# A change to a kernel

A Trainium2 kernel in Tile. Each change is traced through the code before it is run; then its result is given, and at the end why.

## The inputs

From the reference program:

~~~python
D_MODEL = 1024
BATCH = 1
SEQ = 512
DEPTH = 1
CHUNK = 64
D_RNN = 1280
H_RNN = 16
RNN_BLOCK = D_RNN // H_RNN
CONV_A = 4
LRU_C = 8.0
H_ATT = 16
HEAD_DIM = 64
D_ATT = H_ATT * HEAD_DIM
Q_BLOCK = 128
D_FF = 3 * D_MODEL
CONV_F = 3
N_BRANCH = 2
D_IN = 2 * D_RNN + 3 * D_ATT + H_ATT + N_BRANCH * D_MODEL
RMS_EPS = 1e-6
kernel_name = "hybrid_rglru_forgetting_attn_convffn_block"
_drawn_inputs = setup_inputs
def setup_inputs(seed: int = 0) -> dict:
    key = jax.random.key(seed)
    ks = jax.random.split(key, 24)
    f32 = jnp.float32
    nrm = lambda k, shape, fan_in: jax.random.normal(k, shape, f32) * (fan_in ** -0.5)
    gain = lambda k: 1.0 + 0.05 * jax.random.normal(k, (DEPTH, D_MODEL), f32)
    small = lambda k, shape: 0.01 * jax.random.normal(k, shape, f32)
    u = jax.random.uniform(ks[9], (DEPTH, D_RNN), f32, 0.9, 0.999)
    a0 = u ** (1.0 / LRU_C)
    lru_lambda = jnp.log(a0) - jnp.log1p(-a0)
    return {
        "x": jax.random.normal(ks[0], (BATCH, SEQ, D_MODEL), f32),
        "mix_norm_pre": gain(ks[1]),
        "mix_norm_post": gain(ks[2]),
        "w_in": nrm(ks[3], (DEPTH, D_MODEL, D_IN), D_MODEL),
        "conv_a_w": nrm(ks[4], (DEPTH, CONV_A, D_RNN), CONV_A),
        "conv_a_b": small(ks[5], (DEPTH, D_RNN)),
        "w_rg_a": nrm(ks[6], (DEPTH, H_RNN, RNN_BLOCK, RNN_BLOCK), RNN_BLOCK),
        "b_rg_a": small(ks[7], (DEPTH, D_RNN)),
        "w_rg_x": nrm(ks[8], (DEPTH, H_RNN, RNN_BLOCK, RNN_BLOCK), RNN_BLOCK),
        "b_rg_x": small(ks[10], (DEPTH, D_RNN)),
        "lru_lambda": lru_lambda,
        "b_forget": jax.random.uniform(ks[11], (DEPTH, H_ATT), f32, 1.0, 4.0),
        "b_merge": small(ks[12], (DEPTH, N_BRANCH, D_MODEL)),
        "w_proj_a": nrm(ks[13], (DEPTH, D_RNN, D_MODEL), D_RNN),
        "w_proj_b": nrm(ks[14], (DEPTH, D_ATT, D_MODEL), D_ATT),
        "w_out": nrm(ks[15], (DEPTH, D_MODEL, D_MODEL), D_MODEL),
        "ffn_norm_pre": gain(ks[16]),
        "ffn_norm_post": gain(ks[17]),
        "w_up": nrm(ks[18], (DEPTH, D_MODEL, 2 * D_FF), D_MODEL),
        "conv_f_w": nrm(ks[19], (DEPTH, CONV_F, 2 * D_FF), CONV_F),
        "conv_f_b": small(ks[20], (DEPTH, 2 * D_FF)),
        "w_down": nrm(ks[21], (DEPTH, D_FF, D_MODEL), D_FF),
    }
def setup_inputs(seed=0):
    import zlib
    import numpy as np
    out = dict(_drawn_inputs(seed))
    spreads = {}
    factors = {'b_rg_a': 40.017, 'b_rg_x': 24.726, 'b_merge': 8.0, 'conv_f_b': 6.921}
    for name, (base, spread) in spreads.items():
        noise = np.random.default_rng([zlib.crc32(name.encode()), seed]).standard_normal(out[name].shape)
        drawn = base * np.exp(spread * noise) if base else spread * noise
        out[name] = __import__('jax').numpy.asarray(drawn.astype(out[name].dtype))
    for name, factor in factors.items():
        out[name] = (out[name] * factor).astype(out[name].dtype)
    return out
~~~

## The kernel

This version passes the check below. Parts that the changes do not touch are left out, as marked.

~~~python
from contextlib import ExitStack
import concourse.bass as bass
import concourse.tile as tile
from concourse import mybir
from concourse.masks import make_identity
from concourse._compat import with_exitstack
F32 = mybir.dt.float32
F32R = mybir.dt.float32r
AF = mybir.ActivationFunctionType
ALU = mybir.AluOpType
AX = mybir.AxisListType
PSUM = bass.MemoryType.PSUM
P = 128
S = 512
D = 1024
KD = D // P
NT = S // P
DR = 1280
TR = DR // P
RB = 80
DF = 3072
JF = DF // P
H = 16
HD = 64
EPS = 1e-6
NEG = -1e30
O_XA, O_GA, O_Q, O_K, O_V, O_F, O_MA, O_MB = 0, 1280, 2560, 3584, 4608, 5632, 5648, 6672
C_CAW, C_CAB, C_BA, C_BX, C_LAM = 0, 40, 50, 60, 70
C_CFW, C_CFB, C_MA, C_MB, C_BF = 80, 224, 272, 280, 288
NC = 289
def rg_halo():
    out = []
    for t in range(TR):
        b0, b1 = (P * t) // RB, (P * t + P - 1) // RB
        runs = []
        if b0 * RB < P * t:
            runs.append((b0 * RB, P * t))
        if (b1 + 1) * RB > P * (t + 1):
            runs.append((P * (t + 1), (b1 + 1) * RB))
        out.append(runs)
    return out
PA_ORDER = [(e, 0) for e in range(3)] + [(e, 1) for e in range(3)] + [(e, i) for e in range(3, KD) for i in range(2)]
HALO = rg_halo()
HROWS = [sum(b - a for a, b in runs) for runs in HALO]
@with_exitstack
def kernel_body(
    ctx: ExitStack,
    tc: tile.TileContext,
    x: bass.AP,
# ... lines 50 to 59 left out
):
    nc = tc.nc
    act, dve, pool, pe = nc.scalar, nc.vector, nc.gpsimd, nc.tensor
    cpool = ctx.enter_context(tc.tile_pool(name="consts", bufs=1))
    wpool = ctx.enter_context(tc.tile_pool(name="weights", bufs=4))
    pspool = ctx.enter_context(tc.tile_pool(name="psum", bufs=8, space=PSUM))
    small = ctx.enter_context(tc.tile_pool(name="small", bufs=4))
    def bank(name):
        return pspool.tile([P, 512], F32, tag="ps", name=name)
    xv = x.rearrange("(t p) d -> p t d", p=P)
    ov = out.rearrange("(t p) d -> p t d", p=P)
    HALVES = (slice(0, 512), slice(512, 1024))
    ident = cpool.tile([P, P], F32, name="ident")
    make_identity(nc, ident)
    epst = cpool.tile([P, 1], F32, name="epst")
    pool.memset(epst, EPS)
    cpt = cpool.tile([P, NC], F32, name="cpt")
    def col(c):
        return cpt[:, c : c + 1]
    class Split:
        def __init__(self, src, shape, name, pl=None):
            n = 1
            for d in shape:
                n *= d
            self.shape = shape
            pl = pl or wpool
            self.raw = wpool.tile([P, n], F32, tag="raw", name=f"raw_{name}", padded_shape=[P, 1024])
            self.wh = pl.tile([P, n], F32R, tag="wh", name=f"wh_{name}", padded_shape=[P, 1024])
            self.wl = pl.tile([P, n], F32R, tag="wl", name=f"wl_{name}", padded_shape=[P, 1024])
            nc.sync.dma_start(self.shaped(self.raw), src)
        def shaped(self, a):
            return a if len(self.shape) == 1 else a.rearrange("p (a b) -> p a b", a=self.shape[0])
        def hi(self):
            act.copy(self.wh, self.raw)
        def lo(self, engine):
            engine.tensor_tensor(out=self.wl, in0=self.raw, in1=self.wh.bitcast(F32), op=ALU.subtract)
        def parts(self):
            return self.shaped(self.wh), self.shaped(self.wl)
    def cols(w, c0):
        return w[:, c0 : c0 + P].rearrange("(k p) e -> p k e", p=P), (KD, P)
    def rows(w, k):
        return w[k * P : (k + 1) * P, :], (D,)
    order = [(f"xa{t}", *cols(w_in, O_XA + t * P)) for t in range(TR)]
    order += [(f"ga{t}", *cols(w_in, O_GA + t * P)) for t in range(TR)]
    for e, i in PA_ORDER:
        if True:
            src = w_pa[i * 640 : (i + 1) * 640, e * P : (e + 1) * P]
            order.append((f"pa{e}_{i}", src.rearrange("(k p) e -> p k e", p=P), (5, P)))
# ... lines 108 to 124 left out
    order += [(f"dn{k}", *rows(w_down, k)) for k in range(JF)]
    where = {name: i for i, (name, _, _) in enumerate(order)}
    ready, emitted, special = {}, [0], {}
    def fetch(i):
        while emitted[0] <= min(i, len(order) - 1):
            n, src, shape = order[emitted[0]]
            w = Split(src, shape, n, special.get(n))
            w.hi()
            w.lo(dve)
            ready[n] = w.parts()
            emitted[0] += 1
    def unit(name, ahead=2):
        i = where[name]
        fetch(i + ahead)
        return ready.pop(name)
    def mm3(dst, ah, al, bh, bl, first, last):
        pe.matmul(dst, ah, bh, start=first, stop=False)
        pe.matmul(dst, ah, bl, start=False, stop=False)
        pe.matmul(dst, al, bh, start=False, stop=last)
    def project(dst, unit, ah, al, lo=0, hi=S):
        wh, wl = unit
        for k in range(KD):
            mm3(dst[:, lo:hi], wh[:, k], wl[:, k], ah[:, k, lo:hi], al[:, k, lo:hi], k == 0, k == KD - 1)
    def rstd_of(ss, name):
        sd = small.tile([P, 1], F32, tag="sd", name=f"sd_{name}")
        act.activation(out=sd, in_=ss, func=AF.Sqrt, bias=epst, scale=1.0 / D)
        rs = small.tile([P, 1], F32, tag="rs", name=f"rs_{name}")
        dve.reciprocal(rs, sd)
        return rs
    def turn_block(xn, t, g, name):
        pt = bank(f"tr_{name}_{t}_{g}")
        for i in range(4):
            k = 4 * g + i
            pe.transpose(pt[:, i * P : (i + 1) * P], xn[:, k * P : (k + 1) * P], ident)
        return pt.rearrange("p (a b) -> p a b", a=4)
    def turned_hi(pv, t, g, ah):
        return act.copy(ah[:, 4 * g : 4 * g + 4, t * P : (t + 1) * P], pv)
    def turned_lo(pv, t, g, ah, al):
        dst = (slice(None), slice(4 * g, 4 * g + 4), slice(t * P, (t + 1) * P))
        return dve.tensor_tensor(out=al[dst], in0=pv, in1=ah[dst].bitcast(F32), op=ALU.subtract)
    def to_channels(xn, t, ah, al, name):
        for g in range(2):
            pv = turn_block(xn, t, g, name)
            turned_hi(pv, t, g, ah)
            turned_lo(pv, t, g, ah, al)
    def log1p_exp_neg(z, shape, pl, name):
        n = shape[1]
        def tl(tag):
            return pl.tile(shape, F32, tag=f"lp_{tag}", name=f"lp_{tag}_{name}", bufs=1)
        y = tl("y")
        dve.scalar_tensor_tensor(out=y, in0=z, scalar=-1.0, in1=z, op0=ALU.mult, op1=ALU.max)
        act.activation(out=y, in_=y, func=AF.Exp, scale=-1.0)
        d = tl("d")
        dve.tensor_scalar(out=d, in0=y, scalar1=2.0, scalar2=None, op0=ALU.add)
        dve.reciprocal(d, d)
        s = tl("s")
        dve.tensor_tensor(out=s, in0=y, in1=d, op=ALU.mult)
        dve.tensor_tensor(out=d, in0=s, in1=s, op=ALU.mult)
        dve.tensor_scalar(out=y, in0=d, scalar1=1.0 / 17.0, scalar2=None, op0=ALU.mult)
        for c in (15, 13, 11, 9, 7, 5, 3):
            dve.scalar_tensor_tensor(out=y, in0=y, scalar=1.0 / c, in1=d, op0=ALU.add, op1=ALU.mult)
        dve.scalar_tensor_tensor(out=s, in0=y, scalar=1.0, in1=s, op0=ALU.add, op1=ALU.mult)
        return s
    mstk = ExitStack()
    gstk = ExitStack()
    yastk = ExitStack()
    hpool = mstk.enter_context(tc.tile_pool(name="hT", bufs=1))
    hh = hpool.tile([P, KD, S], F32R, name="hh")
    hl = hpool.tile([P, KD, S], F32R, name="hl")
    sp4 = cpool.tile([P, TR], F32, name="sp4")
    sp8 = cpool.tile([P, TR], F32, name="sp8")
    hb = cpool.tile([P, 2 * KD], F32, name="hb")
    with ExitStack() as rg:
        rt, ixt, tt = {}, {}, {}
        last_act = [None]
        def ga_proj(t):
            pg = bank(f"ga{t}")
            project(pg, unit(f"ga{t}"), hh, hl)
            return pg
        with ExitStack() as r0:
            xpool = r0.enter_context(tc.tile_pool(name="xc", bufs=6, side="right", reuse_waits="tile"))
            gwpool = r0.enter_context(tc.tile_pool(name="rgw", bufs=2, side="right", reuse_waits="tile"))
            xc, xh, xl = {}, {}, {}
            def conv_a(t, ps):
                xc[t] = xpool.tile([P, S], F32, tag="xc", name=f"xc{t}")
                xh[t] = xpool.tile([P, S], F32R, tag="xh", name=f"xh{t}")
                xl[t] = xpool.tile([P, S], F32R, tag="xl", name=f"xl{t}")
                act.activation(out=xc[t], in_=ps, func=AF.Identity, scale=col(C_CAW + 4 * t + 3), bias=col(C_CAB + t))
                for j in (2, 1, 0):
                    s = 3 - j
                    dve.scalar_tensor_tensor(
                        out=xc[t][:, s:], in0=ps[:, : S - s], scalar=col(C_CAW + 4 * t + j),
                        in1=xc[t][:, s:], op0=ALU.mult, op1=ALU.add)
            def split_a(t):
                act.copy(xh[t], xc[t])
                dve.tensor_tensor(out=xl[t], in0=xc[t], in1=xh[t].bitcast(F32), op=ALU.subtract)
            gw = {}
            def gate_prep(t):
                n = HROWS[t]
                raw = gwpool.tile([P, 4, P], F32, tag="graw", name=f"graw{t}")
                gh = gwpool.tile([P, 4, P], F32R, tag="gh", name=f"gh{t}")
                gl = gwpool.tile([P, 4, P], F32R, tag="gl", name=f"gl{t}")
# ... lines 227 to 231 left out
                th = gwpool.tile([P, S], F32R, tag="halo_h", name=f"halo_h{t}")
# ... lines 233 to 237 left out
                else:
                    tl = gwpool.tile([P, S], F32R, tag="halo_l", name=f"halo_l{t}", bufs=1)
# ... lines 240 to 246 left out
            def gate_mm(t):
                n = HROWS[t]
                gh, gl, th, tl = gw.pop(t)
                pgs = [bank(f"gate{t}_{g}") for g in range(2)]
                for g, pg in enumerate(pgs):
                    mm3(pg, gh[:, g], gl[:, g], xh[t], xl[t], True, False)
                    if tl is None:
                        pe.matmul(pg, gh[: 3 * n, 2 + g], th[: 3 * n], start=False, stop=True)
                    else:
                        mm3(pg, gh[:n, 2 + g], gl[:n, 2 + g], th[:n], tl[:n], False, True)
                return pgs
            def gate_act(t, pgs):
                rt[t] = rpool.tile([P, S], F32, tag="r", name=f"r{t}")
                ixt[t] = rpool.tile([P, S], F32, tag="ix", name=f"ix{t}")
                tt[t] = rpool.tile([P, S], F32, tag="tt", name=f"tt{t}")
                act.activation(out=rt[t], in_=pgs[0], func=AF.Sigmoid, bias=col(C_BA + t))
                yield
                act.activation(out=ixt[t], in_=pgs[1], func=AF.Sigmoid, bias=col(C_BX + t))
                last_act[0] = act.activation(out=tt[t], in_=rt[t], func=AF.Tanh, scale=sp4[:, t : t + 1])
                pool.tensor_tensor(out=ixt[t], in0=ixt[t], in1=xc[t], op=ALU.mult)
            NF = 4
            with tc.tile_pool(name="pre", bufs=2, reuse_waits="tile") as pre:
# ... lines 269 to 271 left out
                warm = small.tile([P, 1], F32, name="warm", bufs=1)
                gone = pre.tile([1, D + P], F32, name="gone", bufs=1)
# ... lines 274 to 276 left out
                xts = [pre.tile([P, D], F32, tag="xt", name=f"xt{t}", bufs=NT) for t in range(NT)]
# ... lines 278 to 291 left out
                for i in range(2):
                    pe.matmul(pgain[i], gone[:, D:], gone[:, 512 * i : 512 * i + 512], start=True, stop=True)
                xns, rss, ptr, lasts = {}, {}, {}, [None, None]
                def sumsq(t):
                    xns[t] = pre.tile([P, D], F32, tag="xn", name=f"xn{t}")
                    s2 = small.tile([P, 2], F32, tag="s2", name=f"s2_p{t}")
                    for i, c in enumerate(HALVES):
                        act.activation(out=xns[t][:, c], in_=xts[t][:, c], func=AF.Square, accum_out=s2[:, i : i + 1])
                    ss = small.tile([P, 1], F32, tag="ss", name=f"ss_p{t}")
                    dve.tensor_tensor(out=ss, in0=s2[:, 0:1], in1=s2[:, 1:2], op=ALU.add)
                    rss[t] = rstd_of(ss, f"p{t}")
                def scaled(t, g):
                    c = HALVES[g]
                    dve.scalar_tensor_tensor(out=xns[t][:, c], in0=xts[t][:, c], scalar=rss[t], in1=pgain[g],
                                             op0=ALU.mult, op1=ALU.mult)
                def turn(t, g):
                    ptr[t, g] = turn_block(xns[t], t, g, "p")
                def evac_hi(t, g):
                    lasts[0] = turned_hi(ptr[t, g], t, g, hh)
                def evac_lo(t, g):
                    lasts[1] = turned_lo(ptr[t, g], t, g, hh, hl)
                def half(i, lo, hi):
                    wh, wl = us[i].parts()
                    ps = pss[i][:, lo:hi]
                    for k in range(KD):
                        pe.matmul(ps, wh[:, k], hh[:, k, lo:hi], start=k == 0, stop=False)
                        pe.matmul(ps, wh[:, k], hl[:, k, lo:hi], start=False, stop=False)
                    for k in range(KD):
                        pe.matmul(ps, wl[:, k], hh[:, k, lo:hi], start=False, stop=k == KD - 1)
                sumsq(0)
                scaled(0, 0)
                turn(0, 0)
                scaled(0, 1)
                turn(0, 1)
                sumsq(1)
                scaled(1, 0)
                turn(1, 0)
                evac_hi(0, 0)
                evac_lo(0, 0)
                scaled(1, 1)
                turn(1, 1)
                us[0].hi()
                us[0].lo(pool)
                evac_hi(1, 0)
                evac_lo(1, 0)
                evac_hi(0, 1)
                evac_lo(0, 1)
                evac_hi(1, 1)
                evac_lo(1, 1)
                half(0, 0, 256)
                us[1].hi()
                us[1].lo(pool)
                sumsq(2)
                scaled(2, 0)
                scaled(2, 1)
                us[2].hi()
                us[2].lo(pool)
                sumsq(3)
                scaled(3, 0)
                scaled(3, 1)
                us[3].hi()
                us[3].lo(pool)
                half(1, 0, 256)
                for t in (2, 3):
                    for g in range(2):
                        turn(t, g)
                        evac_hi(t, g)
                        evac_lo(t, g)
# ... lines 360 to 364 left out
                for i in lasts:
                    after.enter_context(tc.issue_after(i.ins))
                lm = pre.tile([P, TR], F32, name="lm", bufs=1)
                lam = cpt[:, C_LAM : C_LAM + TR]
# ... lines 369 to 384 left out
            rpool = rg.enter_context(tc.tile_pool(name="rgate", bufs=TR, reuse_waits="tile"))
# ... lines 386 to 403 left out
        yapool = yastk.enter_context(tc.tile_pool(name="ya", bufs=1, side="right", reuse_waits="tile"))
        yh = yapool.tile([P, TR, S], F32R, name="yh")
        yl = yapool.tile([P, TR, S], F32R, name="yl")
        gpool = rg.enter_context(tc.tile_pool(name="gelu", bufs=3, reuse_waits="tile"))
        def batch(ops):
            with tc.issue_after(last_act[0].ins):
                for op in ops:
                    last_act[0] = op()
        def rg_exp(t):
            return lambda: act.activation(out=rt[t], in_=rt[t], func=AF.Exp, scale=sp8[:, t : t + 1])
        def rg_sqrt(t):
            return lambda: act.activation(out=tt[t], in_=tt[t], func=AF.Sqrt)
        def inflow(t):
            i = dve.scalar_tensor_tensor(out=tt[t], in0=rt[t], scalar=1.0, in1=tt[t], op0=ALU.add, op1=ALU.mult)
            pool.tensor_tensor(out=tt[t], in0=tt[t], in1=ixt[t], op=ALU.mult)
            return i
        def scan(t):
            dve.tensor_tensor_scan(out=ixt[t], data0=rt[t], data1=tt[t], initial=0.0, op0=ALU.mult, op1=ALU.add)
        def gate_out(t):
            gl = gpool.tile([P, S], F32, tag="gelu", name=f"gelu{t}")
            if t == 0:
                batch([lambda: act.activation(out=gl, in_=gas[t], func=AF.Gelu_apprx_tanh)])
            else:
                act.activation(out=gl, in_=gas[t], func=AF.Gelu_apprx_tanh)
            dve.tensor_tensor(out=gl, in0=gl, in1=ixt[t], op=ALU.mult)
            act.copy(yh[:, t], gl)
            dve.tensor_tensor(out=yl[:, t], in0=gl, in1=yh[:, t].bitcast(F32), op=ALU.subtract)
        for t in range(4, TR):
# ... lines 432 to 434 left out
            elif t == 5:
                batch([rg_sqrt(i) for i in range(TR)])
                for i in range(TR):
                    behind = inflow(i)
                fetch(where["ga8"])
                with tc.issue_after(behind.ins):
                    for i in range(TR):
                        scan(i)
            elif t == 6:
                for i in range(4):
                    gate_out(i)
            elif t >= 7:
                gate_out(t - 3)
        gate_out(TR - 3)
        gate_out(TR - 2)
        gate_out(TR - 1)
    papool = mstk.enter_context(tc.tile_pool(name="pa", bufs=1, reuse_waits="tile"))
    pa = papool.tile([P, KD, S], F32, name="pa")
# ... lines 453 to 463 left out
    vpool = mstk.enter_context(tc.tile_pool(name="vy", bufs=9, reuse_waits="tile"))
    vt, yb = {}, {}
    cnpool = mstk.enter_context(tc.tile_pool(name="cn", bufs=1, reuse_waits="tile"))
    tgpool = mstk.enter_context(tc.tile_pool(name="tg", bufs=3, reuse_waits="tile"))
    cnh = cnpool.tile([H, S], F32R, name="cnh", bufs=1)
    cnl = cnpool.tile([H, S], F32R, name="cnl", bufs=1)
    with tc.tile_pool(name="forget", bufs=1, reuse_waits="tile") as fp:
        fr = fp.tile([P, KD, H], F32, name="fr")
        nc.sync.dma_start(fr, w_in[:, O_F : O_F + H].rearrange("(k p) e -> p k e", p=P))
        fw = fp.tile([P, KD, 48], F32R, name="fw")
        pool.memset(fw[:, :, H:32].bitcast(F32), 0.0)
        act.copy(fw[:, :, 0:H], fr)
        dve.tensor_tensor(out=fw[:, :, 32:48], in0=fr, in1=fw[:, :, 0:H].bitcast(F32), op=ALU.subtract)
# ... lines 477 to 480 left out
        z = fp.tile([H, S], F32, name="z")
# ... lines 482 to 486 left out
        ones = fp.tile([H, S], F32, name="ones")
        pool.memset(ones, 1.0)
        cum = fp.tile([H, S], F32, name="cum")
        dve.tensor_tensor_scan(out=cum, data0=ones, data1=z, initial=0.0, op0=ALU.mult, op1=ALU.add)
        act.activation(out=cnh, in_=cum, func=AF.Copy, scale=-1.0)
        dve.scalar_tensor_tensor(out=cnl, in0=cum, scalar=-1.0, in1=cnh.bitcast(F32), op0=ALU.mult, op1=ALU.subtract)
    for c in range(2):
        prs = range(4 * c, 4 * c + 4)
        for p in prs:
            vt[p] = vpool.tile([P, NT, 4, HD], F32R, tag="vy", name=f"v{p}")
        pv = [bank(f"v{c}_{t}") for t in range(NT)]
        for u in range(4):
            wh, wl = unit(f"v{c}_{u}")
            for t in range(NT):
                tok = slice(t * P, (t + 1) * P)
                for i in range(2):
                    k = 2 * u + i
                    pe.matmul(pv[t], hh[:, k, tok], wh[:, i], start=k == 0, stop=False)
                    pe.matmul(pv[t], hh[:, k, tok], wl[:, i], start=False, stop=False)
                    pe.matmul(pv[t], hl[:, k, tok], wh[:, i], start=False, stop=k == KD - 1)
        for t in range(NT):
            pvv = pv[t].rearrange("p (q j d) -> p q j d", q=4, j=2)
            for q, p in enumerate(prs):
                vh = vt[p][:, t, 0:4:3, :]
                act.copy(vh, pvv[:, q])
                dve.tensor_tensor(out=vt[p][:, t, 1:3, :], in0=pvv[:, q], in1=vh.bitcast(F32), op=ALU.subtract)
    def gate_tile(e, which):
        c = 0 if which == "ma" else KD
        pg = bank(f"{which}{e}")
        project(pg, unit(f"{which}{e}"), hh, hl)
        tg = tgpool.tile([P, S], F32, tag="tg", name=f"tg_{which}{e}")
        act.activation(out=tg, in_=pg, func=AF.Tanh, scale=0.5, bias=hb[:, c + e : c + e + 1])
        return tg
    with ExitStack() as at:
        apool = at.enter_context(tc.tile_pool(name="attn", bufs=2, reuse_waits="tile"))
        identr = apool.tile([P, P], F32R, name="identr", bufs=1)
        dve.tensor_copy(identr, ident)
        maskf = apool.tile([P, P], F32, name="maskf", bufs=1)
        pool.memset(maskf, 0.0)
        pool.affine_select(
            out=maskf, in_=maskf, compare_op=ALU.is_ge, fill=NEG, base=0,
            pattern=[[-1, P]], channel_multiplier=1)
        maskr = apool.tile([P, P], F32R, name="maskr", bufs=1)
        dve.tensor_copy(maskr, maskf)
        X2 = [apool.tile([66, S], F32R, name=f"X2_{i}", bufs=1) for i in range(2)]
        for t_ in X2:
            pool.memset(t_[64:66].bitcast(F32), 8.0)
        nx2 = [0]
        def prep_alloc(p):
            res = []
            for h in (2 * p, 2 * p + 1):
                X1 = apool.tile([P, S], F32R, tag="X1", name=f"X1_{h}", bufs=3)
                Y1 = apool.tile([P, S], F32R, tag="Y1", name=f"Y1_{h}", bufs=3)
                Y2 = apool.tile([66, S], F32R, tag="Y2", name=f"Y2_{h}", bufs=3)
                nc.gpsimd.dma_start(Y2[64:65], cnh[h : h + 1])
                nc.gpsimd.dma_start(Y2[65:66], cnl[h : h + 1])
                res.append((X1, X2[h % 2], Y1, Y2))
            return res
        def prep_q(p, pq, ops):
            for j in range(2):
                r = slice(HD * j, HD * (j + 1))
                X1, x2, _, _ = ops[j]
                act.copy(X1[0:64], pq[r])
                dve.tensor_tensor(out=X1[64:128], in0=pq[r], in1=X1[0:64].bitcast(F32), op=ALU.subtract)
                pool.tensor_copy(x2[0:64], X1[0:64].bitcast(F32))
        def prep_k(p, pk, ops):
            for j in range(2):
                r = slice(HD * j, HD * (j + 1))
                _, _, Y1, Y2 = ops[j]
                act.copy(Y1[0:64], pk[r])
                dve.tensor_tensor(out=Y2[0:64], in0=pk[r], in1=Y1[0:64].bitcast(F32), op=ALU.subtract)
                pool.tensor_copy(Y1[64:128], Y1[0:64].bitcast(F32))
        PTO = [0, 512, 1024, 896]
        PO = [0, 128, 384, 768]
        def scores(p, ops):
            res = []
            for j in range(2):
                h = 2 * p + j
                X1, x2, Y1, Y2 = ops[j]
                b02, b1, b3 = bank(f"s{h}a"), bank(f"s{h}b"), bank(f"s{h}c")
                reg = [b02[:, 0:128], b1[:, 0:256], b02[:, 128:512], b3]
                Pt = apool.tile([P, 1280], F32, tag="P", name=f"P{h}")
                mx = small.tile([P, NT], F32, tag="mx", name=f"mx{h}")
                sm = small.tile([P, NT], F32, tag="sm", name=f"sm{h}")
                for bs in ((3,), (2, 0), (1,)):
                    for b in bs:
                        w = P * (b + 1)
                        q = slice(b * P, (b + 1) * P)
                        pe.matmul(reg[b], X1[:, q], Y1[:, 0:w], start=True, stop=False)
                        pe.matmul(reg[b], x2[:, q], Y2[:, 0:w], start=False, stop=False)
                        pe.matmul(reg[b][:, b * P : w], identr, maskr, start=False, stop=True)
                    for b in bs:
                        dve.reduce_max(mx[:, b : b + 1], reg[b], axis=AX.X)
                dve.tensor_scalar(out=mx, in0=mx, scalar1=-0.125, scalar2=None, op0=ALU.mult)
                for b in (3, 2, 0, 1):
                    w = P * (b + 1)
                    act.activation(out=Pt[:, PO[b] : PO[b] + w], in_=reg[b], func=AF.Exp,
                                   bias=mx[:, b : b + 1], scale=0.125, accum_out=sm[:, b : b + 1])
                res.append((Pt, sm))
            return res
        def normalise(pts):
            for Pt, sm in pts:
                dve.reciprocal(sm, sm)
                for b in (3, 2, 0, 1):
                    w = P * (b + 1)
                    dve.tensor_scalar(out=Pt[:, PO[b] : PO[b] + w], in0=Pt[:, PO[b] : PO[b] + w],
                                      scalar1=sm[:, b : b + 1], scalar2=None, op0=ALU.mult)
        def pt(p, pts):
            res = []
            for j in range(2):
                h = 2 * p + j
                Pt = pts[j][0]
                th = apool.tile([P, 1280], F32R, tag="PTh", name=f"PTh{h}")
                tl = apool.tile([P, 1280], F32R, tag="PTl", name=f"PTl{h}")
                for g, kbs in enumerate(((0,), (1, 3), (2,))):
                    tb = bank(f"pt{h}_{g}")
                    o = 0
                    for kb in kbs:
                        for b in range(kb, NT):
                            pe.transpose(tb[:, o : o + P], Pt[:, PO[b] + kb * P : PO[b] + (kb + 1) * P], ident)
                            o += P
                    d = slice(512 * g, 512 * g + o)
                    act.copy(th[:, d], tb[:, 0:o])
                    dve.tensor_tensor(out=tl[:, d], in0=tb[:, 0:o], in1=th[:, d].bitcast(F32), op=ALU.subtract)
                res.append((th, tl))
            return res
        def av(p, pts):
            y = apool.tile([P, S], F32, tag="y", name=f"y{p}", bufs=2)
            tmp = apool.tile([P, S], F32, tag="ytmp", name=f"ytmp{p}", bufs=2)
            for j in range(2):
                th, tl = pts[j]
                po = bank(f"av{2 * p + j}")
                for kb in range(NT):
                    st = vt[p][:, kb, 2 * j : 2 * j + 2, :].rearrange("p a b -> p (a b)")
                    d = slice(PTO[kb], PTO[kb] + S - kb * P)
                    pe.matmul(po[:, kb * P :], st, th[:, d], start=kb == 0, stop=False)
                    pe.matmul(po[:, kb * P :], st, tl[:, d], start=False, stop=kb == NT - 1)
                r = slice(HD * j, HD * (j + 1))
                o = slice(HD * (1 - j), HD * (2 - j))
                act.copy(tmp[r], po[o])
                dve.tensor_tensor(out=y[r], in0=po[r], in1=tmp[r], op=ALU.add)
            yb[p] = vpool.tile([P, 2, S], F32R, tag="vy", name=f"yb{p}")
            act.copy(yb[p][:, 0], y)
# ... lines 630 to 653 left out
    mgpool = gstk.enter_context(tc.tile_pool(name="merged", bufs=1, side="right", reuse_waits="tile"))
    mh = mgpool.tile([P, KD, S], F32R, name="mh")
    ml = mgpool.tile([P, KD, S], F32R, name="ml")
    for e in range(KD):
# ... lines 658 to 663 left out
        tg = tgs[e]
        dve.scalar_tensor_tensor(out=tg, in0=tg, scalar=1.0, in1=pb, op0=ALU.add, op1=ALU.mult)
        pool.tensor_tensor(out=tg, in0=tg, in1=pa[:, e], op=ALU.add)
        act.activation(out=mh[:, e], in_=tg, func=AF.Copy, scale=0.5)
        dve.scalar_tensor_tensor(out=ml[:, e], in0=tg, scalar=0.5, in1=mh[:, e].bitcast(F32),
                                 op0=ALU.mult, op1=ALU.subtract)
    mstk.close()
    fstk = ctx.enter_context(ExitStack())
    xpool = fstk.enter_context(tc.tile_pool(name="x2", bufs=1, reuse_waits="tile"))
    x2t = xpool.tile([P, NT, D], F32, name="x2t")
    nc.sync.dma_start(x2t, xv)
    h2pool = fstk.enter_context(tc.tile_pool(name="h2T", bufs=1, reuse_waits="tile"))
    h2h = h2pool.tile([P, KD, S], F32R, name="h2h")
    h2l = h2pool.tile([P, KD, S], F32R, name="h2l")
    def out_matmuls(acc, toks, k, ah, al, wh, wl, nk, halves=(0, 1)):
        for t in toks:
            tok = slice(t * P, (t + 1) * P)
            for hf in halves:
                c = slice(512 * hf, 512 * hf + 512)
                dst = acc[t][hf]
                pe.matmul(dst, ah[:, tok], wh[:, c], start=k == 0, stop=False)
                pe.matmul(dst, ah[:, tok], wl[:, c], start=False, stop=False)
                pe.matmul(dst, al[:, tok], wh[:, c], start=False, stop=k == nk - 1)
    NU = 3
    with ExitStack() as mix:
        npool = mix.enter_context(tc.tile_pool(name="norm", bufs=2, reuse_waits="tile"))
        wfpool = mix.enter_context(tc.tile_pool(name="wfirst", bufs=2 * NU, reuse_waits="tile"))
        for j in range(NU):
            special[f"up{j}"] = special[f"up{j + JF}"] = wfpool
        gb = [npool.tile([P, D], F32, name=f"gain{i}", bufs=1) for i in range(2)]
        for i in range(2):
            nc.sync.dma_start(gb[i], gains[i + 1 : i + 2, :].partition_broadcast(P))
        def mix_norm(t, acc):
            u = npool.tile([P, D], F32, tag="u", name=f"u{t}")
            xn = npool.tile([P, D], F32, tag="xn", name=f"xn2_{t}")
            s2 = small.tile([P, 2], F32, tag="s2", name=f"s2_mix{t}")
            for i, c in enumerate(HALVES):
                act.activation(out=xn[:, c], in_=acc[t][i], func=AF.Square, accum_out=s2[:, i : i + 1])
                dve.tensor_tensor(out=u[:, c], in0=acc[t][i], in1=gb[0][:, c], op=ALU.mult)
            yield
            ss = small.tile([P, 1], F32, tag="ss", name=f"ss_mix{t}")
            dve.tensor_tensor(out=ss, in0=s2[:, 0:1], in1=s2[:, 1:2], op=ALU.add)
            rs = rstd_of(ss, f"mix{t}")
            s3 = small.tile([P, 2], F32, tag="s2", name=f"s2_f{t}")
            for i, c in enumerate(HALVES):
                dve.scalar_tensor_tensor(out=x2t[:, t, c], in0=u[:, c], scalar=rs, in1=x2t[:, t, c],
                                         op0=ALU.mult, op1=ALU.add)
                act.activation(out=xn[:, c], in_=x2t[:, t, c], func=AF.Square, accum_out=s3[:, i : i + 1])
            yield
            ss = small.tile([P, 1], F32, tag="ss", name=f"ss_f{t}")
            dve.tensor_tensor(out=ss, in0=s3[:, 0:1], in1=s3[:, 1:2], op=ALU.add)
            rs = rstd_of(ss, f"f{t}")
            for c in HALVES:
                dve.scalar_tensor_tensor(out=xn[:, c], in0=x2t[:, t, c], scalar=rs, in1=gb[1][:, c],
                                         op0=ALU.mult, op1=ALU.mult)
            yield
            to_channels(xn, t, h2h, h2l, "f")
        def out_phase(ph, acc, steps):
            late = []
            for k in range(KD):
                wh, wl = unit(f"wo{ph}_{k}")
                if k < KD - 2:
                    out_matmuls(acc, sorted(acc), k, mh[:, k], ml[:, k], wh, wl, KD)
                else:
                    late.append((k, mh[:, k], ml[:, k], wh, wl))
                for g in steps.get(k, ()):
                    next(g, None)
            for t in sorted(acc):
                for args in late:
                    out_matmuls(acc, (t,), *args, KD)
# ... lines 734 to 741 left out
        first = []
        for j in range(NU):
            for e in (j, j + JF):
                first.append((bank(f"up{e}"), unit(f"up{e}", 0)))
        g2, g3 = mix_norm(2, acc[1]), mix_norm(3, acc[1])
        for g in (g2, g3, g2, g2, g3, g3):
            next(g)
        for i, f in enumerate(first):
            project(*f, h2h, h2l, 0, 256)
            if i == 3:
                next(g2, None)
        next(g3, None)
        for ps, u in first:
            project(ps, u, h2h, h2l, 256, S)
    ypool = fstk.enter_context(tc.tile_pool(name="ff", bufs=1, reuse_waits="tile"))
    yf = ypool.tile([P, JF, S], F32, name="yf")
    upool = fstk.enter_context(tc.tile_pool(name="up", bufs=3, reuse_waits="tile"))
    def conv_f(e, ps, tag):
        c = upool.tile([P, S], F32, tag=tag, name=f"u{e}")
        act.activation(out=c, in_=ps, func=AF.Identity, scale=col(C_CFW + 3 * e + 2), bias=col(C_CFB + e))
        for j in (1, 0):
            s = 2 - j
            dve.scalar_tensor_tensor(out=c[:, s:], in0=ps[:, : S - s], scalar=col(C_CFW + 3 * e + j),
                                     in1=c[:, s:], op0=ALU.mult, op1=ALU.add)
        return c
    def glu(j, pg, pv):
        g = conv_f(j, pg, "cg")
        act.activation(out=g, in_=g, func=AF.Gelu_apprx_tanh)
        v = conv_f(j + JF, pv, "cv")
        pool.tensor_tensor(out=yf[:, j], in0=g, in1=v, op=ALU.mult)
    for j in range(NU):
        glu(j, first[2 * j][0], first[2 * j + 1][0])
    for j in range(NU, JF):
        pss = []
        for e in (j, j + JF):
            ps = bank(f"up{e}")
            project(ps, unit(f"up{e}"), h2h, h2l)
            pss.append(ps)
        glu(j, *pss)
    dpool = fstk.enter_context(tc.tile_pool(name="down", bufs=3, reuse_waits="tile"))
    gpost = dpool.tile([P, D], F32, name="gpost", bufs=1)
    nc.sync.dma_start(gpost, gains[3:4, :].partition_broadcast(P))
    acc = {t: [bank(f"dn{t}_{i}") for i in range(2)] for t in range(NT)}
    late = []
    for k in range(JF):
        wh, wl = unit(f"dn{k}")
        ah = dpool.tile([P, S], F32R, tag="ah", name=f"ah{k}")
        al = dpool.tile([P, S], F32R, tag="al", name=f"al{k}")
        act.copy(ah, yf[:, k])
        dve.tensor_tensor(out=al, in0=yf[:, k], in1=ah.bitcast(F32), op=ALU.subtract)
        if k < JF - 2:
            out_matmuls(acc, range(NT), k, ah, al, wh, wl, JF)
        else:
            late.append((k, ah, al, wh, wl))
    for t in range(NT):
        for hf in range(2):
            for args in late:
                out_matmuls(acc, (t,), *args, JF, (hf,))
        o = dpool.tile([P, D], F32, tag="o", name=f"o{t}", bufs=2)
        junk = dpool.tile([P, D], F32, tag="junk", name=f"junk{t}", bufs=1)
        s2 = small.tile([P, 2], F32, tag="s2", name=f"s2_o{t}")
        for i, c in enumerate(HALVES):
            act.activation(out=junk[:, c], in_=acc[t][i], func=AF.Square, accum_out=s2[:, i : i + 1])
        dve.tensor_tensor(out=o[:, HALVES[0]], in0=acc[t][0], in1=gpost[:, HALVES[0]], op=ALU.mult)
        ss = small.tile([P, 1], F32, tag="ss", name=f"ss_o{t}")
        dve.tensor_tensor(out=ss, in0=s2[:, 0:1], in1=s2[:, 1:2], op=ALU.add)
        dve.tensor_tensor(out=o[:, HALVES[1]], in0=acc[t][1], in1=gpost[:, HALVES[1]], op=ALU.mult)
        rs = rstd_of(ss, f"o{t}")
        for c in HALVES:
            dve.scalar_tensor_tensor(out=o[:, c], in0=o[:, c], scalar=rs, in1=x2t[:, t, c],
                                     op0=ALU.mult, op1=ALU.add)
            nc.sync.dma_start(ov[:, t, c], o[:, c])
_INS = ["x", "gains", "cp", "w_in", "rgw", "w_proj_a", "w_proj_b", "w_out", "w_up", "w_down"]
_OUTS = [((S, D), "float32")]
def _lay_out(ins):
    import numpy as np
    f = lambda n: np.asarray(ins[n])[0]
    cp = np.zeros((P, NC), np.float32)
    tiles = lambda v: v.reshape(-1, P).T
# ... lines 821 to 830 left out
    rg = np.zeros((P, TR, 4, P), np.float32)
    for g, name in enumerate(("w_rg_a", "w_rg_x")):
        w = f(name)
        def block_rows(r0, r1, t, dst):
            for b in range(H):
                a0, a1 = max(RB * b, r0), min(RB * (b + 1), r1)
                c0, c1 = max(RB * b, P * t), min(RB * (b + 1), P * (t + 1))
                if a0 < a1 and c0 < c1:
                    dst[a0 - r0 : a1 - r0, c0 - P * t : c1 - P * t] = w[
                        b, a0 - RB * b : a1 - RB * b, c0 - RB * b : c1 - RB * b]
        for t in range(TR):
            block_rows(P * t, P * (t + 1), t, rg[:, t, g])
            o = 0
            for _ in range(3 if 3 * HROWS[t] <= P else 1):
                for r0, r1 in HALO[t]:
                    block_rows(r0, r1, t, rg[o : o + r1 - r0, t, 2 + g])
# ... lines 847 to 851 left out
def kernel(**inputs):
# ... lines 853 to 860 left out
    for name in _INS:
        a = _np.ascontiguousarray(laid[name])
        arrays[f"in_{name}_dram"] = a
        args.append(nc.dram_tensor(f"in_{name}_dram", a.shape, _mybir.dt.from_np(a.dtype), kind="ExternalInput").ap())
    for i, (shape, dtype) in enumerate(_OUTS):
        dt = _mybir.dt.from_np(_np.dtype(dtype))
        args.append(nc.dram_tensor(f"out_{i}_dram", shape, dt, kind="ExternalOutput").ap())
# ... lines 868 to 872 left out
~~~

## The check

Each version is built for the chip and then run in the instruction-level simulator with its race detector on. The run must end, and the outputs must be finite and agree with the reference within bounds. A version can fail by a data race, a semaphore race, a deadlock, NaN or inf, wrong values, a read of memory that it has not written, or a refusal by the build. The simulator fills memory that was never written with NaN and refuses most reads of bytes that still belong to an earlier tile. Tile gives a tile its slot at its first write; tiles of one tag take their slots in the order in which the code first writes them, while other ready work may be reordered; a deadlock over slots is found when the kernel is built.

## Change 1, to the kernel above

~~~diff
--- before.py
+++ after.py
@@ -6,6 +6,7 @@
 from concourse._compat import with_exitstack
 F32 = mybir.dt.float32
 F32R = mybir.dt.float32r
+BF16 = mybir.dt.bfloat16
 AF = mybir.ActivationFunctionType
 ALU = mybir.AluOpType
 AX = mybir.AxisListType
@@ -71,6 +72,8 @@
     HALVES = (slice(0, 512), slice(512, 1024))
     ident = cpool.tile([P, P], F32, name="ident")
     make_identity(nc, ident)
+    identr = cpool.tile([P, P], F32R, name="identr")
+    dve.tensor_copy(identr, ident)
     epst = cpool.tile([P, 1], F32, name="epst")
     pool.memset(epst, EPS)
     cpt = cpool.tile([P, NC], F32, name="cpt")
@@ -155,7 +158,7 @@
         pt = bank(f"tr_{name}_{t}_{g}")
         for i in range(4):
             k = 4 * g + i
-            pe.transpose(pt[:, i * P : (i + 1) * P], xn[:, k * P : (k + 1) * P], ident)
+            pe.transpose(pt[:, i * P : (i + 1) * P].bitcast(F32R), xn[:, k * P : (k + 1) * P].bitcast(F32R), identr)
         return pt.rearrange("p (a b) -> p a b", a=4)
     def turned_hi(pv, t, g, ah):
         return act.copy(ah[:, 4 * g : 4 * g + 4, t * P : (t + 1) * P], pv)
@@ -165,8 +168,8 @@
     def to_channels(xn, t, ah, al, name):
         for g in range(2):
             pv = turn_block(xn, t, g, name)
-            turned_hi(pv, t, g, ah)
-            turned_lo(pv, t, g, ah, al)
+            i = turned_hi(pv, t, g, ah), turned_lo(pv, t, g, ah, al)
+        return i
     def log1p_exp_neg(z, shape, pl, name):
         n = shape[1]
         def tl(tag):
@@ -320,18 +323,18 @@
                         pe.matmul(ps, wl[:, k], hh[:, k, lo:hi], start=False, stop=k == KD - 1)
                 sumsq(0)
                 scaled(0, 0)
+                sumsq(1)
+                us[0].hi()
+                us[0].lo(pool)
+                scaled(1, 0)
                 turn(0, 0)
+                turn(1, 0)
                 scaled(0, 1)
                 turn(0, 1)
-                sumsq(1)
-                scaled(1, 0)
-                turn(1, 0)
                 evac_hi(0, 0)
                 evac_lo(0, 0)
                 scaled(1, 1)
                 turn(1, 1)
-                us[0].hi()
-                us[0].lo(pool)
                 evac_hi(1, 0)
                 evac_lo(1, 0)
                 evac_hi(0, 1)
@@ -440,6 +443,8 @@
                 with tc.issue_after(behind.ins):
                     for i in range(TR):
                         scan(i)
+                        if i == 4:
+                            fetch(where["ga9"])
             elif t == 6:
                 for i in range(4):
                     gate_out(i)
@@ -519,15 +524,15 @@
         return tg
     with ExitStack() as at:
         apool = at.enter_context(tc.tile_pool(name="attn", bufs=2, reuse_waits="tile"))
-        identr = apool.tile([P, P], F32R, name="identr", bufs=1)
-        dve.tensor_copy(identr, ident)
         maskf = apool.tile([P, P], F32, name="maskf", bufs=1)
         pool.memset(maskf, 0.0)
         pool.affine_select(
             out=maskf, in_=maskf, compare_op=ALU.is_ge, fill=NEG, base=0,
             pattern=[[-1, P]], channel_multiplier=1)
-        maskr = apool.tile([P, P], F32R, name="maskr", bufs=1)
-        dve.tensor_copy(maskr, maskf)
+        maskb = apool.tile([P, P], BF16, name="maskb", bufs=1)
+        dve.tensor_copy(maskb, maskf)
+        identb = apool.tile([P, P], BF16, name="identb", bufs=1)
+        dve.tensor_copy(identb, ident)
         X2 = [apool.tile([66, S], F32R, name=f"X2_{i}", bufs=1) for i in range(2)]
         for t_ in X2:
             pool.memset(t_[64:66].bitcast(F32), 8.0)
@@ -574,7 +579,7 @@
                         q = slice(b * P, (b + 1) * P)
                         pe.matmul(reg[b], X1[:, q], Y1[:, 0:w], start=True, stop=False)
                         pe.matmul(reg[b], x2[:, q], Y2[:, 0:w], start=False, stop=False)
-                        pe.matmul(reg[b][:, b * P : w], identr, maskr, start=False, stop=True)
+                        pe.matmul(reg[b][:, b * P : w], identb, maskb, start=False, stop=True)
                     for b in bs:
                         dve.reduce_max(mx[:, b : b + 1], reg[b], axis=AX.X)
                 dve.tensor_scalar(out=mx, in0=mx, scalar1=-0.125, scalar2=None, op0=ALU.mult)
@@ -603,7 +608,7 @@
                     o = 0
                     for kb in kbs:
                         for b in range(kb, NT):
-                            pe.transpose(tb[:, o : o + P], Pt[:, PO[b] + kb * P : PO[b] + (kb + 1) * P], ident)
+                            pe.transpose(tb[:, o : o + P].bitcast(F32R), Pt[:, PO[b] + kb * P : PO[b] + (kb + 1) * P].bitcast(F32R), identr)
                             o += P
                     d = slice(512 * g, 512 * g + o)
                     act.copy(th[:, d], tb[:, 0:o])
@@ -685,6 +690,7 @@
                 pe.matmul(dst, ah[:, tok], wl[:, c], start=False, stop=False)
                 pe.matmul(dst, al[:, tok], wh[:, c], start=False, stop=k == nk - 1)
     NU = 3
+    turned = {}
     with ExitStack() as mix:
         npool = mix.enter_context(tc.tile_pool(name="norm", bufs=2, reuse_waits="tile"))
         wfpool = mix.enter_context(tc.tile_pool(name="wfirst", bufs=2 * NU, reuse_waits="tile"))
@@ -717,7 +723,7 @@
                 dve.scalar_tensor_tensor(out=xn[:, c], in0=x2t[:, t, c], scalar=rs, in1=gb[1][:, c],
                                          op0=ALU.mult, op1=ALU.mult)
             yield
-            to_channels(xn, t, h2h, h2l, "f")
+            turned[t] = to_channels(xn, t, h2h, h2l, "f")
         def out_phase(ph, acc, steps):
             late = []
             for k in range(KD):
@@ -766,11 +772,15 @@
         return c
     def glu(j, pg, pv):
         g = conv_f(j, pg, "cg")
-        act.activation(out=g, in_=g, func=AF.Gelu_apprx_tanh)
+        last_act[0] = act.activation(out=g, in_=g, func=AF.Gelu_apprx_tanh)
         v = conv_f(j + JF, pv, "cv")
         pool.tensor_tensor(out=yf[:, j], in0=g, in1=v, op=ALU.mult)
     for j in range(NU):
         glu(j, first[2 * j][0], first[2 * j + 1][0])
+    with ExitStack() as after:
+        for i in turned[NT - 1]:
+            after.enter_context(tc.issue_after(i.ins))
+        fetch(where[f"up{NU}"] + 3)
     for j in range(NU, JF):
         pss = []
         for e in (j, j + JF):
@@ -781,6 +791,8 @@
     dpool = fstk.enter_context(tc.tile_pool(name="down", bufs=3, reuse_waits="tile"))
     gpost = dpool.tile([P, D], F32, name="gpost", bufs=1)
     nc.sync.dma_start(gpost, gains[3:4, :].partition_broadcast(P))
+    with tc.issue_after(last_act[0].ins):
+        act.activation(out=warm, in_=epst, func=AF.Sqrt)
     acc = {t: [bank(f"dn{t}_{i}") for i in range(2)] for t in range(NT)}
     late = []
     for k in range(JF):
@@ -797,7 +809,7 @@
         for hf in range(2):
             for args in late:
                 out_matmuls(acc, (t,), *args, JF, (hf,))
-        o = dpool.tile([P, D], F32, tag="o", name=f"o{t}", bufs=2)
+        o = dpool.tile([P, D], F32, tag="o", name=f"o{t}", bufs=4)
         junk = dpool.tile([P, D], F32, tag="junk", name=f"junk{t}", bufs=1)
         s2 = small.tile([P, 2], F32, tag="s2", name=f"s2_o{t}")
         for i, c in enumerate(HALVES):
@@ -807,8 +819,9 @@
         dve.tensor_tensor(out=ss, in0=s2[:, 0:1], in1=s2[:, 1:2], op=ALU.add)
         dve.tensor_tensor(out=o[:, HALVES[1]], in0=acc[t][1], in1=gpost[:, HALVES[1]], op=ALU.mult)
         rs = rstd_of(ss, f"o{t}")
-        for c in HALVES:
-            dve.scalar_tensor_tensor(out=o[:, c], in0=o[:, c], scalar=rs, in1=x2t[:, t, c],
+        for i, c in enumerate(HALVES):
+            eng = pool if i == (t == NT - 1) else dve
+            eng.scalar_tensor_tensor(out=o[:, c], in0=o[:, c], scalar=rs, in1=x2t[:, t, c],
                                      op0=ALU.mult, op1=ALU.add)
             nc.sync.dma_start(ov[:, t, c], o[:, c])
 _INS = ["x", "gains", "cp", "w_in", "rgw", "w_proj_a", "w_proj_b", "w_out", "w_up", "w_down"]
~~~

### Trace

1. Hunks in order.
 - `BF16` is defined. `identr` [P,P] F32R moves into `cpool`, written by `dve.tensor_copy`.
 - `turn_block` transposes with F32R views. `to_channels` returns its last pair of instructions.
 - The prologue order changes: `sumsq(1)`, `us[0]` and `scaled(1, 0)` come earlier.
 - `fetch(where["ga9"])` is placed inside the scan loop.
 - `maskb`/`identb` in bf16 replace `maskr` and the local `identr`. The mask matmul changes, and so does the transpose in `pt`.
 - `turned` is added; `glu` records `last_act[0]`; four up units are fetched early.
 - A warm Sqrt is added. Tag `o` goes to 4 bufs. Half of the last `scalar_tensor_tensor` work goes to Pool.

2. Who writes `identr` before its first reader? `make_identity` fills `ident`, then `dve.tensor_copy(identr, ident)` writes all 128x128 elements. The first reader is `turn(0, 0)`. Tile draws the read-after-write edge from this code order, and 0 and 1 are exact in F32R. Closed.

3. Are the F32R transposes legal and exact? Output, data and identity are all F32R: `pt[...].bitcast(F32R)`, `xn[...].bitcast(F32R)`, `identr`. The output is 4 bytes wide, 128 columns at offsets 0, 128, 256, 384, inside one 2 KiB bank. The Trainium skill's PSUM page says that a transpose writes the input dtype uncast and that the two-slot hazard concerns 1- and 2-byte elements, so addresses are sound.
 `xn` and `Pt` were written as F32 and not rounded. Would a pass through F32R drop low bits? An uncast transfer keeps them. Should some path round, `turned_lo` would subtract already rounded data, giving an error near one F32R rounding in activations, finite. Would the build object to F32-written bytes read as F32R? `pool.memset(t_[64:66].bitcast(F32), 8.0)` feeds `pe.matmul(reg[b], x2[:, q], ...)` in the same way, though only with a constant. No printed line decides the general case, so a residual risk stays.

4. Prologue. `xn` has 2 slots: `sumsq(0)` takes one, `sumsq(1)` the other. `sumsq(2)` comes after `turn(0,1)` and `turn(1,1)`, as before. `scaled(1, 0)` follows `sumsq(1)`, which makes `rss[1]`, and `turn(1, 0)` follows it; `scaled(0, 1)` still precedes `turn(0, 1)`.
 Banks: `pss[3]` and `pgain` 2 make 3, then tr 0_0, 1_0, 0_1, 1_1 make 7. `half(0)` writes the eighth, and `half(1)` takes one that an evacuated tr bank frees. By t=2 the four tr banks have evacuations already traced. `us[0].lo(pool)` still follows `us[0].hi()`, and both precede `half(0, 0, 256)`. The allocation of `us` and `pss` is left out, but nothing in it moves. No cycle forms.

5. Could `fetch(where["ga9"])` wait on its own consumer? `wpool` has 4 slots per tag. `unit("ga5")` emits through ga7 and the existing fetch adds ga8. With ga9, units 6, 7, 8 and 9 are outstanding and ga9 takes ga5's slot. That needs ga5's matmuls traced earlier and able to run. Lines 432-434 are left out; the `elif t == 5` shape is consistent with the projection at the loop head. Those matmuls need a bank: ga0..ga5 are 6 of 8, and none depends on a scan.
 The `issue_after(behind.ins)` edge reaches only DVE instructions, so ga9's `lo` sits behind the last inflow, an earlier instruction. At t=7 `unit("ga7")` finds ga9 emitted. At t=8, the next unit reuses ga6's slot, already consumed. The order is acyclic.

6. bf16 mask. `maskf` is 0 or -1e30; bf16 has an 8-bit exponent, so -1e30 stays finite. Column sums are 1 × mask plus 0 × finite, so no NaN. Both operands are bf16, output is F32 in PSUM, `start=False, stop=True`. Region b=3 receives columns 384..511, b=0 receives 0..127. The group's first matmul wrote every one of those columns. For b=2 and b=0 in `b02`, region 2 finishes its group before region 0 starts, as the loop order is kept. The scores after exp are 0 for masked entries.

7. Space in the attention phase, bytes per partition: h 32768, pa 16384, vy 36864, cn 4096, tg 6144, weights 49152, total 145408. `apool`: P, PTh, PTl 30720; X1, Y1, Y2 18432; X2 4096; y and ytmp 8192; constants 512+256+256; total 62464. `cpool` is about 2432 and `small` about 800. The sum is 211104 against about 208 KiB, and equals the old one: `cpool` gained 512 and `apool` lost 512.
 The mix phase: x2t 16384, h2 32768, norm 24576, wfirst 49152, weights 49152, merged 32768, constants 3232, giving 208032. It fits by about 4,800.

8. Final phase: x2t 16384, h2 32768, yf 49152, up 12288, weights 49152. `dpool`: ah and al 12288, gpost 4096, o 16384, junk 4096. Together 196608, plus 3232. That holds provided `mgpool` is closed in the left-out lines; the old total plus 32 KiB would have overflowed without that close. The added 8192 bytes fit.

9. Is `turned[NT - 1]` set? `g3` gets three `next` calls, stopping at its third yield. `next(g3, None)` then runs `to_channels` and the assignment. The tuple holds one Act and one DVE instruction, so both edges point backwards in time.
 `fetch(where["up3"] + 3)` emits four units into four slots whose earlier users, the `wo` units, have their matmuls traced. The `first` units use `wfpool`. The exact order list is left out. The next fetch comes with the later `unit(...)` calls, after the first of these four has been projected. This holds without a loop.

10. Warm Sqrt: `warm` is [P,1] in `small`, open to the end, with its own slot, and `epst` is initialised. `last_act[0]` is the j=23 Gelu, an earlier Act instruction. The result feeds nothing.

11. Pool tail. `i == (t == NT - 1)` gives Pool half 0 for t=0..2 and half 1 for t=3. Operands `o`, `rs`, `x2t` are all SBUF, so the PSUM ban is not met. The PSUM reads stay on DVE (`in0=acc[t][...]`). The store `nc.sync.dma_start(ov[:, t, c], o[:, c])` waits for the Pool write through Tile. Each core works on its own partitions and the producer is DVE, so the cross-core staleness does not arise. Whether Pool accepts this op with a pointer scalar is something the Trainium skill does not say; it is an elementwise SBUF operation of the kind Pool runs. With 4 `o` slots each t has its own.

12. Weighing: no ordering, slot or bank fault was found. The riskiest new access is the F32R transpose of unrounded `xn` and `Pt`, closed by the uncast-transpose statement and matching dtypes. The Pool `scalar_tensor_tensor` is second. The forecast is that the version passes, with a build refusal the main alternative.

Verdict before the run: it passes the check (chance of passing: 77 in 100).

### Result

The version was refused by the build.

~~~text
ValueError: I-7969: Engine Pool is invalid for TensorScalarPtr instruction. Must be DVE. A scalar_tensor_tensor runs only on the Vector engine (DVE), and the compiler refuses the program. Use nc.vector.scalar_tensor_tensor
  line 882, in kernel: kernel_body(tc, *args)
  line 824, in kernel_body: eng.scalar_tensor_tensor(out=o[:, c], in0=o[:, c], scalar=rs, in1=x2t[:, t, c],
~~~

## Trying a fix

The message refuses `eng.scalar_tensor_tensor` at line 824: a `scalar_tensor_tensor` runs only on the Vector engine (DVE). Line 882 is only the call of `kernel_body`. The change's line `eng = pool if i == (t == NT - 1) else dve` sets it off: at t=0, i=0 the comparison is 0 == False, so the very first half goes to Pool. Step 11 left open whether Pool takes this op and then assumed it. A repair that keeps work on Pool must give Pool an instruction that it accepts and keep both the product with `rs` and the sum. `dve.tensor_scalar` can scale, as in `normalise`, and `pool.tensor_tensor` can add, as for `tg` and `pa`. Mending here keeps half of each tile's residual work on Pool. No other printed line issues `scalar_tensor_tensor` on Pool.

~~~diff
--- before.py
+++ after.py
@@ -821,7 +821,10 @@
         rs = rstd_of(ss, f"o{t}")
         for i, c in enumerate(HALVES):
-            eng = pool if i == (t == NT - 1) else dve
-            eng.scalar_tensor_tensor(out=o[:, c], in0=o[:, c], scalar=rs, in1=x2t[:, t, c],
-                                     op0=ALU.mult, op1=ALU.add)
+            if i == (t == NT - 1):
+                dve.tensor_scalar(out=o[:, c], in0=o[:, c], scalar1=rs[:, 0:1], scalar2=None, op0=ALU.mult)
+                pool.tensor_tensor(out=o[:, c], in0=o[:, c], in1=x2t[:, t, c], op=ALU.add)
+            else:
+                dve.scalar_tensor_tensor(out=o[:, c], in0=o[:, c], scalar=rs, in1=x2t[:, t, c],
+                                         op0=ALU.mult, op1=ALU.add)
             nc.sync.dma_start(ov[:, t, c], o[:, c])
 _INS = ["x", "gains", "cp", "w_in", "rgw", "w_proj_a", "w_proj_b", "w_out", "w_up", "w_down"]
~~~

Pool now receives only a plain F32 add over SBUF operands, a form the kernel already builds. The product and sum are unchanged in value apart from rounding, and Tile orders scale, add and store through `o`. No tile is added, so the space total stays. The refusal came in the last loop, so the earlier instructions were already constructed. What may still be hidden is a scheduling deadlock from the early fetches or an objection to the F32R transposes of unrounded data. Chance of passing: 84 in 100.

The patched version was refused by the build.

~~~text
DOES NOT COMPILE: [INTERNAL_ERROR] [NCC_INLA001] Unhandled exception with message: === BIR verification failed ===
Reason: Instruction output is consumed by FP32r matmult I-169 but is not rounded to FP32r
Instruction: I-146
Opcode: Activation
Instruction Source: (Activation: I-146)Source Kernel "kernel:"File "kernel.py",line 302
Output index: 0
Argument AP:
Access Pattern: [[1024,128],[1,512]]
Offset: 0
Memory Location: {xn0_144}@SB<0,122656>(128x4096)#Internal DebugInfo: <xn0_144||[128, 1024]>
[cut]
~~~

### A second try, on top of the first

The first fault is gone: Pool's instruction is no longer refused, and a later check shows a fault it hid. I-146, an Activation from line 302, writes the first 512 columns of `xn0` as F32: the Square in `sumsq(0)`. FP32r matmult I-169 is named as consuming it without rounding to FP32r. The change's `turn_block` line casts `xn` to F32R for `pe.transpose`; `.bitcast` renames bytes and rounds nothing. `scaled` also writes `xn` as F32, and `pt` repeats the slip with `Pt`. The tail is cut. Rounding these producers would satisfy the build but discard the low bits that `turned_lo` and `tl` recover, so both transposes need F32 operands with `ident`. Every other part of the change stays, as does `identr`, on which left-out lines may rest.

~~~diff
--- before.py
+++ after.py
@@ -159,5 +159,5 @@
         for i in range(4):
             k = 4 * g + i
-            pe.transpose(pt[:, i * P : (i + 1) * P].bitcast(F32R), xn[:, k * P : (k + 1) * P].bitcast(F32R), identr)
+            pe.transpose(pt[:, i * P : (i + 1) * P], xn[:, k * P : (k + 1) * P], ident)
         return pt.rearrange("p (a b) -> p a b", a=4)
     def turned_hi(pv, t, g, ah):
@@ -609,5 +609,5 @@
                     for kb in kbs:
                         for b in range(kb, NT):
-                            pe.transpose(tb[:, o : o + P].bitcast(F32R), Pt[:, PO[b] + kb * P : PO[b] + (kb + 1) * P].bitcast(F32R), identr)
+                            pe.transpose(tb[:, o : o + P], Pt[:, PO[b] + kb * P : PO[b] + (kb + 1) * P], ident)
                             o += P
                     d = slice(512 * g, 512 * g + o)
~~~

Both transposes return to the form that the passing kernel used, so `xn` and `Pt` are no longer read as F32R and all their bits survive. The printed instructions that write other F32R matmul operands write them as F32R, apart from the constant memsets, which passed before. No space total changes. Scheduling finished before this verification message, so a slot deadlock is unlikely. The simulator has not yet judged the bf16 mask or the early fetches, which is the risk that remains. Chance of passing: 92 in 100.

The patched version passed the check.

The run confirms that the build takes both repairs and that the outputs agree, though the patched version was not run on a chip. The patch cures both faults. It gives up the F32R transposes, and Pool keeps only the residual add of one half of each tile, since `dve.tensor_scalar` does the scaling. Keeping `identr` guessed at left-out lines; no printed line reads it now.

## Why change 1 failed

Two rules decide the case, and both come from the build's messages. A `scalar_tensor_tensor` runs only on DVE, wherever its operands lie. And every instruction that computes data into the tile that an F32R matmul, a transpose included, consumes must write it as F32R; a `.bitcast` on the read does not count as rounding. Constants set by `pool.memset` through an F32 view, such as those in `X2`, are not refused: they stand in the versions that pass. The message names the Square of `sumsq(0)`, although `scaled(0, 0)` overwrites those columns before the transpose, so looking only at the last writer is not enough.

Before the change the tail called `dve.scalar_tensor_tensor` for both halves, and both transposes read `xn` and `Pt` as F32 with `ident`. Those forms protected these lines.

On a chip. The build refuses this version, so no program exists and nothing reaches a chip.

The trace in hindsight. Step 11 reached the right line and resolved the condition correctly. It then granted legality with "it is an elementwise SBUF operation of the kind Pool runs". Placement in SBUF was checked; whether Pool takes the instruction was assumed.

The printed code held a strong hint, though not a proof. Every other printed `scalar_tensor_tensor` is on `dve`, and the printed Pool compute calls are `tensor_tensor`, `tensor_copy`, `memset` and `affine_select`. `inflow` even splits its work into a `dve.scalar_tensor_tensor` and a `pool.tensor_tensor`.

Step 3 asked the right question about F32-written bytes read as F32R and left it as a residual risk. Step 12 then called it "closed by the uncast-transpose statement and matching dtypes". That statement describes what a transpose writes, not what the build asks of the producer of its input. The memset that step 3 cited is a constant, as it said itself; the data operands of the printed F32R matmuls come from F32R tiles.

Step 12 ranked the transposes first and the Pool call second. Both were faults, and the refusal of the second one hid the first. The space sums in steps 7 and 8 recount correctly.

Step 9 is inexact about the slots. `special` moves only `wh` and `wl` of the `first` units to `wfpool`; their `raw` tiles stay in `wpool`. The four early up units therefore take `raw` slots last used by `first` units, not by `wo` units. The `hi` and `lo` that read those tiles are traced earlier, so the step's conclusion is unharmed.

To carry over. When a change moves an instruction to another engine, even through a variable such as `eng`, check that the exact op is allowed on that engine as well as its operands' memory. `scalar_tensor_tensor` must stay on the Vector engine, while the F32 `tensor_tensor` add, subtract and mult on SBUF operands that this kernel uses are accepted on Pool. When a change casts a matmul or transpose operand to F32R, check that every instruction that computes data into that operand's tile writes it as F32R, earlier writers included, and whether the values can afford that rounding.
